# A change to a kernel

A Trainium2 kernel in raw Bass. Each change is traced through the code before it is run; then its result is given, and at the end why.

## The inputs

From the reference program:

~~~python
D_MODEL = 1024
BATCH = 1
SEQ = 512
DEPTH = 1
CHUNK = 64
N_LEFT_CHUNKS = 8
BAND = (N_LEFT_CHUNKS + 1) * CHUNK
D_MIX = D_MODEL
D_ATTN = D_MIX // 2
HEAD_DIM = 64
N_HEADS = D_ATTN // HEAD_DIM
D_POOL = D_MIX - D_ATTN
POOL_WINDOWS = (2, 4, 8, 16)
N_POOL_GROUPS = len(POOL_WINDOWS)
POOL_GROUP_DIM = D_POOL // N_POOL_GROUPS
REL_CLIP = 128
N_REL = 2 * REL_CLIP + 1
D_FF = 2816
D_IN = 3 * D_ATTN + D_POOL
EPS = 1e-6
NEG_INF = -1e30
N_DIFF_HEADS = 4
DIFF_HEAD_DIM = 64
DIFF_V_DIM = 2 * DIFF_HEAD_DIM
DIFF_WIDTH = N_DIFF_HEADS * DIFF_V_DIM
N_MLSTM_HEADS = 4
MLSTM_QK_DIM = 64
MLSTM_V_DIM = 128
MLSTM_WIDTH = N_MLSTM_HEADS * MLSTM_V_DIM
MIX_WIDTH = DIFF_WIDTH + MLSTM_WIDTH
CONV_WIDTH = 4
Q_BLOCK = 128
D_FF_2 = 4 * D_MODEL
ROPE_THETA = 10000.0
IN_WIDTH = sum(IN_SIZES)
IN_OFFSETS = tuple(int(o) for o in np.cumsum(IN_SIZES)[:-1])
CONV_CH = 2 * N_MLSTM_HEADS * MLSTM_QK_DIM
_drawn_inputs = setup_inputs
def setup_inputs(seed=0):
    out = dict(first_inputs(seed))
    for name, value in second_inputs(seed + 1).items():
        if name != "x":
            out[name + "_2"] = value
    return out
def setup_inputs(seed=0):
    import zlib
    import numpy as np
    out = dict(_drawn_inputs(seed))
    spreads = {}
    factors = {'q_norm': 4.405, 'k_norm': 4.821, 'conv_b_2': 8.0, 'b_igate_2': 8.0, 'lambda_k2_2': 6.17}
    for name, (base, spread) in spreads.items():
        noise = np.random.default_rng([zlib.crc32(name.encode()), seed]).standard_normal(out[name].shape)
        drawn = base * np.exp(spread * noise) if base else spread * noise
        out[name] = __import__('jax').numpy.asarray(drawn.astype(out[name].dtype))
    for name, factor in factors.items():
        out[name] = (out[name] * factor).astype(out[name].dtype)
    return out
~~~

## The kernel

This version passes the check below. Parts that the changes do not touch are left out, as marked.

~~~python
from contextlib import ExitStack
import numpy as np
import concourse.bass as bass
# ... lines 4 to 9 stand in the diff
S = 512
TT = S // P
D = 1024
DT = D // P
# ... lines 14 to 27 left out
C_IDENT, C_FLIP, C_SWAP, C_HSUM, C_ONES, C_MASKT, C_CAUSAL = (128 * i for i in range(7))
# ... lines 29 to 31 left out
C_POOL = C_SEL4 + 512
C_ALL = C_POOL + 64
def shape_constants():
    c = np.zeros((P, C_ALL + 2 * S), np.float32)
# ... lines 36 to 44 left out
    c[:, C_ONES:C_ONES + P] = 1.0
# ... lines 46 to 52 left out
    c[:, C_ALL:C_ALL + S] = np.cos(ang)
    c[:, C_ALL + S:] = np.sin(ang) * np.where(p % 64 < 32, -1.0, 1.0)[:, None]
# ... lines 55 to 58 left out
def numbered(sizes):
    first, n = {}, 0
    for name, size in sizes:
        first[name] = n
        n += size
    return first, n
FT = FF // P
FT2 = FF2 // P
BLK, NBLK = numbered([
# ... lines 68 to 72 left out
RES, NRES = numbered([
    ("input", 8),
    ("f1_up0", 2 * HALF), ("f1_dn0", DT), ("f1_up1", 2 * (FT - HALF)), ("f1_dn1", DT),
    ("qk", 8), ("v", 4), ("u", 4), ("poolw", 4), ("out1", 8),
    ("f2_up0", 2 * HALF), ("f2_dn0", DT), ("f2_up1", 2 * (FT - HALF)), ("f2_dn1", DT),
    ("gate", 1), ("dqk", 8), ("dv", 4), ("mqk", 4), ("mo", 4), ("mv", 4), ("out2", 8),
    ("f3_up0", HALF), ("f3_dn0", DT), ("f3_up1", HALF), ("f3_dn1", DT), ("final", 8)])
# ... lines 80 to 88 stand in the diff
    with ExitStack() as ctx:
        def sb(name, shape, dt=F32, stack=ctx):
            return stack.enter_context(nc.sbuf_tensor(name, shape, dt))
        def sem(name):
            return ctx.enter_context(nc.semaphore(name))
        x = sb("x", [P, DT, S])
        part = []
# ... lines 96 to 106 left out
        const = sb("const", [P, C_ALL])
# ... lines 108 to 111 left out
        diag = sb("diag", [P, TT, P])
        sq = sb("sq", [P, 2, S])
        sq_sum = sb("sq_sum", [P, 2, S])
# ... lines 115 to 120 stand in the diff
        pool_gain = sb("pool_gain", [P, 4])
        far = sb("far", [P, HEADS])
        conv_w = sb("conv_w", [P, CONV, 4])
# ... lines 124 to 132 left out
        with ExitStack() as s:
            ff_z = sb("ff_z", [P, 2, S], F32, s)
            ff_u = sb("ff_u", [P, 2, S], F32, s)
            ff_s = sb("ff_s", [P, 2, S], F32, s)
            ff_t = sb("ff_t", [P, 2, S], F32, s)
            y_tmp = sb("y_tmp", [P, 2, S], F32, s)
        with ExitStack() as s:
# ... lines 140 to 146 left out
            with ExitStack() as s2:
# ... lines 148 to 150 left out
                bias = sb("bias", [P, 2, S], F32, s2)
# ... lines 152 to 183 left out
        x_tok = over[2][:, 0:8, :].rearrange("p a b -> p (a b)").rearrange("p (t d) -> p t d", t=TT)
# ... lines 185 to 195 left out
        def turned_keys(h, k, low):
            first = 6 * k + 1 if h % 2 == 0 else 5 * (3 - k)
            return turned[:, low, first:first + TT - k, :].rearrange("p b n -> p (b n)")
# ... lines 199 to 205 stand in the diff
        w_hi, w_lo, w_used = sem("w_hi"), sem("w_lo"), sem("w_used")
        acc_ready, acc_free = sem("acc_ready"), sem("acc_free")
        x_new, xt_hi, xt_lo = sem("x_new"), sem("xt_hi"), sem("xt_lo")
        sq_ready, sq_added = sem("sq_ready"), sem("sq_added")
        stat_ready, std_ready, rcol_ready, diag_ready = sem("stat_ready"), sem("std_ready"), sem("rcol_ready"), sem("diag_ready")
        bc_ready, rstd_ready = sem("bc_ready"), sem("rstd_ready")
        z_ready, s_ready, t_ready, hid_hi, hid_done = sem("z_ready"), sem("s_ready"), sem("t_ready"), sem("hid_hi"), sem("hid_done")
        ev_hi = sem("ev_hi")
        v1 = sem("dve_step")
        pool_step = sem("pool_step")
        gate_in, gain_in, lam_made, lam_summed = sem("gate_in"), sem("gain_in"), sem("lam_products_ready"), sem("lam_summed")
        x_unit, pads_zero = sem("x_unit_ready"), sem("pads_zero")
# ... lines 218 to 221 left out
        CI = lambda c, n=P, rows=P: const[0:rows, c:c + n]
# ... lines 223 to 245 left out
        def fetch(sp, b, src, it=None, step=0, width=P):
# ... lines 247 to 251 left out
            nk = src.shape[1]
            sp.dma_start(dst[:, 0:nk, :], src).then_inc(landed[b % RING], 16)
        def first_blocks(sp):
            for q, m in enumerate(("ffn1_w_gate", "ffn1_w_up")):
                fetch(sp, q, w_dram[m][:, :, 0:P])
        def sp_up(sp, name, mats, ht0, tiles):
            per = RING // len(mats)
            def turn(it):
                q = 0
                for j in range(per):
                    for m in mats:
# ... lines 263 to 266 left out
                        if it is None:
                            src = w_dram[m][:, :, (ht0 + j) * P:(ht0 + j + 1) * P]
                        else:
                            src = w_dram[m][:, :, bass.ds(it * (per * P) + (ht0 + j) * P, P)]
                        fetch(sp, b, src, it, RING)
# ... lines 272 to 292 left out
        out_stored, x_spilled, x_returned, y_final = sem("out_stored"), sem("x_spilled"), sem("x_returned"), sem("out_tile_ready")
        x_spill = [nc.dram_tensor(f"x_spill{i}", [P, DT, S], F32).ap() for i in range(2)]
        rel_pad_dram = nc.dram_tensor("rel_padded_rows", [HEADS, 384], F32).ap()
        y_sq, h_stat, h_std, h_rec, h_bc, qk_full_ready, qk_hi, qk_lo = (sem(n) for n in (
            "head_sq_ready", "head_stat_added", "head_std_ready", "head_rstd_ready", "head_bc_ready",
            "qk_full_ready", "qk_hi_ready", "qk_lo_ready"))
        h_turned, h_rows_hi, h_rows_lo = sem("head_rstd_turned"), sem("head_rows_hi"), sem("head_rows_lo")
        e_rturned, e_rows_hi, e_rows_lo = sem("d_rstd_turned"), sem("d_rows_hi"), sem("d_rows_lo")
        m_rturned, m_rows_hi, m_rows_lo = sem("m_rstd_turned"), sem("m_rows_hi"), sem("m_rows_lo")
        select_made, select4_made = sem("head_select_made"), sem("select4_made")
        b_mm, b_done = sem("bias_product"), sem("bias_ready")
        a_score, a_biased, a_exp, a_prob, a_turned, a_thi, a_tlo, a_out, a_ohi, a_olo = (sem(n) for n in (
            "scores_ready", "scores_biased", "exp_ready", "probs_ready", "probs_turned", "turned_hi",
            "turned_lo", "head_out_ready", "head_out_hi", "head_out_lo"))
        pool_done, pd_hi, pd_lo = sem("pooled"), sem("pooled_hi"), sem("pooled_lo")
        x_scaled = sem("x_scaled")
        g_abs, g_exp, g_ln, g_rows, g_turn, g_cols = (sem(n) for n in (
            "gate_abs", "gate_exp", "gate_ln", "gate_rows_ready", "gate_turned", "gate_cols_ready"))
        rope_in_sem = sem("rope_tables_in")
        rows_filled = sem("rows_filled")
        r_perm, r_cos = sem("rope_swapped"), sem("rope_cos_ready")
        r_full, r_hi, r_lo = sem("rope_ready"), sem("rope_hi"), sem("rope_lo")
        e_score, e_biased, e_exp, e_prob, e_turned, e_thi, e_tlo, e_out, e_sq, e_copied, e_stat, e_std, e_rec, e_bc, e_full, e_hi, e_lo = (
            sem("d_" + n) for n in ("scores_ready", "scores_masked", "exp_ready", "probs_ready", "probs_turned",
                                    "turned_hi", "turned_lo", "out_ready", "sq_ready", "out_copied", "stat_added",
                                    "std_ready", "rstd_ready", "bc_ready", "normed", "normed_hi", "normed_lo"))
        c_sum, c_act, c_hi, c_lo, mo_z, mo_sig = (sem(n) for n in (
            "conv_ready", "conv_silu", "conv_hi", "conv_lo", "gate_o_ready", "gate_o_sigmoid"))
        m_bc, m_score, m_diag, m_exp, m_prod, m_phi, m_plo, m_pv, m_egr, m_nsq, m_ncp, m_dn, m_dsq, m_sqs, m_stat, m_std, m_rec, m_bcr, m_norm, m_hi, m_lo = (
            sem("m_" + n) for n in ("rows_spread", "scores_ready", "diag_ready", "exp_ready", "weights_ready",
                                    "weights_hi", "weights_lo", "values_added", "exp_g_ready", "num_sq_ready",
                                    "num_copied", "den_ready", "den_sq_ready", "sq_sum_ready", "stat_added",
                                    "std_ready", "rstd_ready", "bc_ready", "normed", "normed_hi", "normed_lo"))
        block = ctx.enter_context(nc.Block())
        @block.sync
        def _(sp):
            sp.dma_start(const[:, 0:P], t["const"][:, 0:P]).then_inc(ident_in, 16)
# ... lines 330 to 338 stand in the diff
            sp_cols(sp, "qk", "w_in", 8, 0)
            sp_rows(sp, "v", "w_in", S * 2)
            sp_cols(sp, "u", "w_in", 4, S * 3)
# ... lines 342 to 344 left out
            sp.dma_start(const[:, C_COS:C_COS + 2 * S], t["const"][:, C_ALL:]).then_inc(rope_in_sem, 16)
# ... lines 346 to 372 left out
        def _(act):
            def load(dst, src):
                SMALL.append(1)
                with nc.allow_non_contiguous_dma("small vectors, once"):
                    act.dma_start(dst, src).then_inc(small_in, 16)
# ... lines 378 to 382 left out
            smalls = [(gains[:, i + 1, :], column(t[n][0])) for i, n in enumerate(GAINS[1:])]
            smalls += [(qk_gain[64 * half:64 * half + 64, i:i + 1], t[n].rearrange("a d -> d a"))
                       for i, n in enumerate(("q_norm", "k_norm")) for half in range(2)]
# ... lines 386 to 391 left out
            smalls += [(lam_in[0:64, i:i + 1], t[n].rearrange("a d -> d a"))
                       for i, n in enumerate(("lambda_q1_2", "lambda_k1_2", "lambda_q2_2", "lambda_k2_2"))]
            smalls += [(diff_gain[:], t["diff_norm_2"].rearrange("a d -> d a")),
                       (mlstm_gain[:], t["mlstm_norm_2"][0].rearrange("h d -> d h"))]
            def load_smalls(n):
                for dst, src in smalls[4 * n:4 * n + 4]:
                    load(dst, src)
# ... lines 399 to 401 left out
            def split_hi(b, it=None, step=0):
                if it is None:
                    if b >= NBLK:
                        return
                    act.wait_ge(landed[b % RING], 16 * (b // RING + 1))
                    if b >= RING:
                        act.wait_ge(w_used, b - RING + 1)
                    if b == BLK["gate"]:
                        act.wait_ge(gate_in, 16)
                else:
                    act.wait_ge(landed[b % RING], it * (16 * step // RING) + 16 * (b // RING + 1))
                    act.wait_ge(w_used, it * step + (b - RING + 1))
                for piece in block_parts(b, it):
                    last = act.copy(piece(w_high[b % RING]), piece(w_raw[b % RING]))
                last.then_inc(w_hi, 1)
            def residual(sqk, n, g, dst):
                act.activation(dst[:, n, :], x[:, n, :], ACT.Identity, scale=gains[:, g, n:n + 1]).then_inc(xt_hi, 1)
                if sqk is not None:
                    square(sqk + n, x[:, n, :])
            def square(i, src, scale=1.0):
                if i >= 2:
# ... lines 423 to 428 stand in the diff
                act.wait_ge(bc_ready, SPREAD[name] + 1 + extra)
                act.copy(dst[:], bank[5][:]).then_inc(rstd_ready, 1)
            def up(name, dst, gated, head=None):
                per = 2 if gated else 4
                tiles = FT - HALF if (gated and name.endswith("1")) else HALF
                def turn(it):
                    for j in range(per):
                        c = HID[name] + j
                        val = lambda n: n if it is None else it * per + n
                        def nxt(q):
                            b = BLK[name] + q + AHEAD
                            split_hi(b) if it is None else split_hi(b, it, RING)
                        idx = j if it is None else it * per + j
                        if gated:
                            nxt(2 * j)
                            act.wait_ge(z_ready, val(c + 1))
                            act.activation(ff_s[:, j % 2, :], ff_z[:, j % 2, :], ACT.Silu).then_inc(s_ready, 1)
                            nxt(2 * j + 1)
                            act.wait_ge(t_ready, val(c + 1))
                        else:
                            if it is not None or j > 1:
                                nxt(j)
                            act.wait_ge(acc_free, val(RES[name] + j + 1))
                            if c >= 2:
                                act.wait_ge(hid_done, val(c - 1))
                            act.activation(ff_t[:, j % 2, :], ff_z[:, j % 2, :], ACT.Square).then_inc(t_ready, 1)
                            act.wait_ge(t_ready, val(c + 1))
                        act.copy(dst[:, bass.ds(idx, 1), :] if it is not None else dst[:, idx, :],
                                 ff_t[:, j % 2, :]).then_inc(hid_hi, 1)
                if head is not None:
                    head()
                    turn(None)
                with act.Fori(0 if head is None else 1, tiles // per) as it:
                    turn(it)
            def down(name, blocks, each=None):
                for n in range(DT):
                    for q in range(blocks):
                        split_hi(BLK[name] + n * blocks + q + AHEAD)
                    if each is not None:
                        each(n)
            def head(name):
                def run():
                    norm_std(name)
                    norm_copy(name, rstd)
# ... lines 473 to 484 stand in the diff
                down(f"f{f}_dn0", 2, load_smalls if f == 1 else None)
                up(f"f{f}_up1", hid, True)
                def each(n):
# ... lines 488 to 490 left out
                    if f == 1:
                        residual(SQ["m1"], n, 1, part[0])
                    else:
                        square(SQ["m2"] + 2 * n, y_tmp[:, n % 2, :])
                        act.wait_ge(x_new, n + 1)
                        residual(None, n, 4, part[0])
                        square(SQ["m2"] + 2 * n + 1, x[:, n, :])
                down(f"f{f}_dn1", 1, each)
# ... lines 499 to 504 stand in the diff
                if i == 0:
                    head("m1")()
                act.wait_ge(acc_free, RES["qk"] + i + 1)
                if i >= 2:
                    act.wait_ge(h_stat, i - 1)
                act.activation(head_sq[:, i % 2, :], qk_raw[:, i, :], ACT.Square).then_inc(y_sq, 1)
            for i in range(3):
                split_hi(BLK["v"] + i + AHEAD)
            act.wait_ge(h_stat, 8)
            act.activation(head_std[:], bank[4][:, 0:TT * 2 * HEADS], ACT.Sqrt, scale=1.0 / 64, bias=eps_col[:]).then_inc(h_std, 1)
# ... lines 515 to 517 left out
            for i in range(8):
                if i == 2:
                    split_hi(BLK["v"] + 3 + AHEAD)
                act.wait_ge(qk_full_ready, i + 1)
                act.copy(part[1][:, i, :], qk_full[:, i % 2, :]).then_inc(qk_hi, 1)
            for i in range(TT):
                act.wait_ge(acc_ready, RES["v"] + i + 1)
                act.activation(part[2][:, i, :], bank[(RES["v"] + i) % BANKS][:], ACT.Identity,
                               scale=r_col[:, i:i + 1]).then_inc(ev_hi, 1)
            def toeplitz(h):
                if h >= 2:
                    act.wait_ge(b_mm, h - 1)
                src = rel_pad_dram[h:h + 1, 1:2].copy()
                src = bass.AP(src.tensor, src.offset, [[1, P], [128, 2], [1, P]])
                act.dma_start(toep[:, h % 2, :, :], src).then_inc(toep_in[h % 2], 16)
# ... lines 533 to 536 left out
            def a_expo(u):
# ... lines 538 to 542 left out
                act.activation(a_p[:, u % 3, 0:n], a_s[:, u % 2, 0:n], ACT.Exp, scale=-1.0,
                               bias=a_min[:, u:u + 1], accum_out=a_sum[:, u:u + 1]).then_inc(a_exp, 1)
# ... lines 545 to 558 left out
            for u in range(4 * HEADS + 8):
                if u < 4 * HEADS and u % 8 == 4:
                    split_hi(BLK["u"] + u // 8 + AHEAD)
# ... lines 562 to 572 left out
            split_hi(BLK["poolw"] + AHEAD)
            for g in range(4):
                act.wait_ge(acc_ready, RES["poolw"] + g + 1)
                act.activation(part[1][:, 4 + g, :], bank[(RES["poolw"] + g) % BANKS][:], ACT.Identity,
                               scale=pool_gain[:, g:g + 1]).then_inc(ev_hi, 1)
            for n in range(DT):
                split_hi(BLK["out1"] + n + AHEAD)
                act.wait_ge(acc_free, RES["out1"] + n + 1)
                residual(SQ["f2"], n, 2, part[0])
# ... lines 582 to 587 left out
            split_hi(BLK["gate"] + AHEAD)
            split_hi(BLK["dqk"] + AHEAD)
            act.copy(select4[:], const[0:36, C_SEL4:C_SEL4 + TT * P]).then_inc(select4_made, 1)
            norm_std("m2")
            act.wait_ge(rcol_ready, 1)
            act.activation(std_col[:, TT:2 * TT], r_col[:, 3 * TT:4 * TT], ACT.Sqrt, scale=1.0 / D, bias=eps_col[:]).then_inc(std_ready, 1)
# ... lines 594 to 596 left out
            act.activation(scan[:, 2, :], scan[:, 1, :], ACT.Abs, bias=gate_b[0:MH, 1:2]).then_inc(g_abs, 1)
            act.wait_ge(g_abs, 1)
            act.activation(scan[:, 2, 0:S], scan[:, 2, 0:S], ACT.Exp, scale=-1.0).then_inc(g_exp, 1)
            act.wait_ge(g_exp, 1)
            act.activation(scan[:, 2, 0:S], scan[:, 2, 0:S], ACT.Ln, bias=1.0).then_inc(g_ln, 1)
# ... lines 602 to 611 left out
            for i in range(TT):
                act.wait_ge(acc_ready, RES["dv"] + i + 1)
                act.activation(part[2][:, i, :], bank[(RES["dv"] + i) % BANKS][:], ACT.Identity,
                               scale=r_col[:, TT + i:TT + i + 1]).then_inc(ev_hi, 1)
            def d_expo(u):
# ... lines 617 to 620 left out
                act.activation(d_p[:, u % 6, 0:n], d_s[:, u % 2, 0:n], ACT.Exp, scale=-1.0,
                               bias=d_min[:, u:u + 1], accum_out=d_sum[:, u:u + 1]).then_inc(e_exp, 1)
            def d_square(h):
# ... lines 624 to 626 left out
                act.activation(sq[:, h % 2, :], bank[h % 2][:], ACT.Square).then_inc(e_sq, 1)
# ... lines 628 to 638 left out
            act.activation(head_std[:, 0:TT * DH], bank[2][:, 0:TT * DH], ACT.Sqrt, scale=1.0 / P, bias=eps_col[:]).then_inc(e_std, 1)
# ... lines 640 to 646 left out
            for i in range(4):
                act.wait_ge(c_act, i + 1)
                act.activation(part[1][:, 8 + i, :], c_acc[:, i, :], ACT.Copy, scale=0.125 if i < 2 else 1.0).then_inc(c_hi, 1)
# ... lines 650 to 655 left out
            for i in range(TT):
                act.wait_ge(acc_ready, RES["mv"] + i + 1)
                act.activation(part[2][:, i, :], bank[(RES["mv"] + i) % BANKS][:], ACT.Identity,
                               scale=r_col[:, TT + i:TT + i + 1]).then_inc(ev_hi, 1)
# ... lines 660 to 674 left out
            def m_head(h):
# ... lines 676 to 682 left out
                act.activation(m_sq, bank[h % 2][:], ACT.Square, scale=float(P) ** -0.5).then_inc(m_nsq, 1)
            def m_den_square(h):
                act.wait_ge(m_dn, h + 1)
                act.activation(m_den, m_den, ACT.Square, scale=(EPS / P) ** 0.5).then_inc(m_dsq, 1)
# ... lines 687 to 699 left out
            act.activation(head_std[:, 0:TT * MH], bank[7][:, 0:TT * MH], ACT.Sqrt).then_inc(m_std, 1)
# ... lines 701 to 736 left out
        def _(dve):
# ... lines 738 to 742 left out
            def split_lo(b, it=None, step=0):
                if it is None:
                    if b >= NBLK:
                        return
                    dve.wait_ge(w_hi, b + 1)
                else:
                    dve.wait_ge(w_hi, it * step + (b + 1))
                for piece in block_parts(b, it):
                    last = dve.tensor_tensor(piece(w_low[b % RING]), piece(w_raw[b % RING]), piece(w_high[b % RING]).bitcast(F32),
                                             ALU.subtract)
                last.then_inc(w_lo, 1)
# ... lines 754 to 760 left out
            def norm_spread(col, n_diag):
                if n_diag > 0:
                    dve.wait_ge(bc_ready, n_diag)
                for i in range(TT):
                    last = dve.tensor_scalar(diag[:, i, :], CI(C_IDENT), r_col[:, col + i:col + i + 1], None, ALU.mult)
                last.then_inc(diag_ready, 1)
            def norm(name):
                dve.wait_ge(std_ready, SPREAD[name] + 1)
                link(dve.reciprocal(r_col[:, 0:TT], std_col[:, 0:TT]))
                norm_spread(0, SPREAD[name])
                dve.wait_ge(rstd_ready, SPREAD[name] + 1)
            def up(name, dst, gated, head=None):
                per = 2 if gated else 4
                tiles = FT - HALF if (gated and name.endswith("1")) else HALF
                def turn(it):
                    for j in range(per):
                        c = HID[name] + j
                        val = lambda n: n if it is None else it * per + n
                        rval = lambda n: n if it is None else it * BANKS + n
                        def nxt(q):
                            b = BLK[name] + q + AHEAD
                            split_lo(b) if it is None else split_lo(b, it, RING)
                        idx = j if it is None else it * per + j
                        place = dst[:, idx, :] if it is None else dst[:, bass.ds(idx, 1), :]
                        if gated:
                            r = RES[name] + 2 * j
                            dve.wait_ge(acc_ready, rval(r + 1))
                            dve.tensor_tensor(ff_z[:, j % 2, :], bank[r % BANKS][:], rstd[:], ALU.mult).then_inc(z_ready, 1)
                            nxt(2 * j)
                            dve.wait_ge(acc_ready, rval(r + 2))
                            dve.tensor_tensor(ff_u[:, j % 2, :], bank[(r + 1) % BANKS][:], rstd[:], ALU.mult).then_inc(acc_free, 2)
                            dve.wait_ge(acc_free, rval(r + 2))
                            dve.wait_ge(s_ready, val(c + 1))
                            dve.tensor_tensor(ff_t[:, j % 2, :], ff_s[:, j % 2, :], ff_u[:, j % 2, :], ALU.mult).then_inc(t_ready, 1)
                            nxt(2 * j + 1)
                        else:
                            r = RES[name] + j
                            if it is not None or j > 1:
                                nxt(j)
                            dve.wait_ge(acc_ready, rval(r + 1))
                            dve.scalar_tensor_tensor(ff_z[:, j % 2, :], bank[r % BANKS][:], 0.0, rstd[:],
                                                     ALU.max, ALU.mult).then_inc(acc_free, 1)
                        dve.wait_ge(hid_hi, val(c + 1))
                        dve.tensor_tensor(low_of(dst, place, idx, it), ff_t[:, j % 2, :], place.bitcast(F32), ALU.subtract).then_inc(hid_done, 1)
                low_of = lambda d, place, idx, it: part[2][:, idx, :] if it is None else part[2][:, bass.ds(idx, 1), :]
                if head is not None:
                    head()
                    turn(None)
                with dve.Fori(0 if head is None else 1, tiles // per) as it:
                    turn(it)
            def down(name, blocks, each):
                for n in range(DT):
                    r = RES[name] + n
                    b = BLK[name] + n * blocks + AHEAD
                    if blocks == 2:
                        split_lo(b)
                    acc = result(r)
                    each(n, acc)
                    split_lo(b + blocks - 1)
            def add_half(n, acc):
                dve.scalar_tensor_tensor(x[:, n, :], acc[:], 0.5, x[:, n, :], ALU.mult, ALU.add).then_inc(acc_free, 1)
            dve.memset(eps_col[:], EPS).then_inc(consts_made, 1)
            dve.memset(r_col[:], 0.0).then_inc(consts_made, 1)
            for n in range(DT):
                acc = result(RES["input"] + n)
# ... lines 826 to 836 stand in the diff
                for i in range(2):
                    last = dve.tensor_tensor(lam_pr[0:64, i:i + 1], lam_in[0:64, 2 * i:2 * i + 1],
                                             lam_in[0:64, 2 * i + 1:2 * i + 2], ALU.mult)
                last.then_inc(lam_made, 1)
# ... lines 841 to 843 left out
            def lam_finish():
                dve.wait_ge(ev_hi, 2)
                link(dve.tensor_tensor(neg_lam[:], lam_ex[:, 1:2], lam_ex[:, 0:1], ALU.subtract))
                link(dve.tensor_scalar(neg_lam[:], neg_lam[:], -LAM_INIT, None, ALU.add))
            def ffn(f, hid):
                up(f"f{f}_up0", hid, True, lambda: norm(f"f{f}"))
                down(f"f{f}_dn0", 2, add_half)
                up(f"f{f}_up1", hid, True)
                if f == 1:
                    small_products()
                def one(n, acc):
                    add_half(n, acc)
                    residual_lo("m1", n, 1, part[0])
                def two(n, acc):
                    dve.scalar_tensor_tensor(y_tmp[:, n % 2, :], acc[:], 0.5, x[:, n, :], ALU.mult, ALU.add).then_inc(acc_free, 1)
                    dve.wait_ge(acc_free, RES["f2_dn1"] + n + 1)
                    dve.tensor_scalar(x[:, n, :], y_tmp[:, n % 2, :], gains[:, 3, n:n + 1], None, ALU.mult).then_inc(x_new, 1)
                    residual_lo("m2", n, 4, part[0])
                down(f"f{f}_dn1", 1, one if f == 1 else two)
            ffn(1, part[1])
            split_lo(BLK["qk"] + AHEAD)
            norm("m1")
# ... lines 866 to 869 left out
            for i in range(8):
                acc = result(RES["qk"] + i)
                dve.tensor_tensor(qk_raw[:, i, :], acc[:], rstd[:], ALU.mult).then_inc(acc_free, 1)
                if i > 0:
                    split_lo(BLK["qk"] + i + AHEAD)
            def values_lo(name, col, seen):
                for i in range(TT):
                    acc = result(RES[name] + i)
                    dve.wait_ge(ev_hi, seen + i + 1)
# ... lines 879 to 884 stand in the diff
            dve.wait_ge(h_std, 1)
            dve.reciprocal(head_rstd[:], head_std[:]).then_inc(h_rec, 1)
            dve.wait_ge(h_rows_hi, 1)
# ... lines 888 to 893 left out
            for i in range(8):
                if i == 2:
                    split_lo(BLK["v"] + 3 + AHEAD)
# ... lines 897 to 905 left out
            def a_bias(h):
                dve.wait_ge(b_mm, h + 1)
                o = bias[:, h % 2, :]
                dve.tensor_scalar(o[:, 0:256], const[:, C_ONES:C_ONES + 1].broadcast_to([P, 256]), far[:, h:h + 1], None, ALU.mult)
                dve.tensor_copy(o[0:64, 256:448], bank[2][0:64, 0:192])
                dve.tensor_copy(o[64:128, 256:512], bank[2][64:128, 0:256]).then_inc(b_done, 1)
            def a_min_of(u):
# ... lines 913 to 919 left out
                dve.tensor_tensor_reduce(out=a_s[:, u % 2, 0:n], in0=bank[4 + u % 2][:, 0:n],
                                         in1=bias[:, h % 2, S - n:S], scale=1.0, scalar=3e38, op0=ALU.add,
                                         op1=ALU.min, accum_out=a_min[:, u:u + 1]).then_inc(a_biased, 1)
# ... lines 923 to 942 left out
            for s_ in range(2):
                link(dve.memset(bias[0:64, s_, 448:512], BIG))
            for h in range(2):
                a_bias(h)
            for u in range(4 * HEADS + 8):
# ... lines 948 to 959 left out
                if u < 4 * HEADS and u % 8 == 4:
                    split_lo(BLK["u"] + u // 8 + AHEAD)
# ... lines 962 to 966 left out
            split_lo(BLK["poolw"] + AHEAD)
# ... lines 968 to 972 left out
            for n in range(DT):
                acc = result(RES["out1"] + n)
                dve.tensor_tensor(x[:, n, :], acc[:], x[:, n, :], ALU.add).then_inc(acc_free, 1)
# ... lines 976 to 983 left out
            dve.wait_ge(std_ready, SPREAD["m2"] + 1)
# ... lines 985 to 987 left out
            dve.wait_ge(std_ready, SPREAD["m2"] + 2)
# ... lines 989 to 992 left out
            dve.wait_ge(rstd_ready, SPREAD["m2"] + 1)
# ... lines 994 to 1022 left out
            def rope_sum(i):
# ... lines 1024 to 1026 left out
                dve.tensor_tensor(rope_c[:, i % 2, :], rope_c[:, i % 2, :], rope_s[:, i % 2, :], ALU.add).then_inc(r_full, 1)
# ... lines 1028 to 1047 left out
            def d_min_of(u):
# ... lines 1049 to 1052 left out
                dve.tensor_tensor_reduce(out=d_s[:, u % 2, 0:n], in0=bank[4 + u % 2][:, 0:n],
                                         in1=d_mask[:, S - n:S], scale=1.0, scalar=3e38, op0=ALU.add,
                                         op1=ALU.min, accum_out=d_min[:, u:u + 1]).then_inc(e_biased, 1)
            def d_combine(w):
# ... lines 1057 to 1062 left out
                dve.scalar_tensor_tensor(p0, p1, d_lam[:, w % 16:w % 16 + 1], p0, ALU.mult, ALU.add).then_inc(e_prob, 1)
# ... lines 1064 to 1098 left out
            def rstd_rows_lo(src, hi_sem, lo_sem):
                dve.wait_ge(hi_sem, 1)
                dve.tensor_tensor(rstd_rows[32:32 + MH, :], src[0:MH, :], rstd_rows[0:MH, :].bitcast(F32), ALU.subtract).then_inc(lo_sem, 1)
# ... lines 1102 to 1116 left out
            def m_diag_of(h):
                dve.wait_ge(m_bc, 2 * h + 1)
                dve.tensor_tensor(m_dm[:], bank[2][:].rearrange("p (k n) -> p k n", n=P),
                                  const[:, C_MASKT:C_MASKT + P].rearrange("p (a n) -> p a n", a=1).broadcast_to([P, TT, P]),
                                  ALU.add).then_inc(m_diag, 1)
# ... lines 1122 to 1140 left out
            def m_sum(h):
                dve.wait_ge(m_nsq, h + 1)
                dve.wait_ge(m_dsq, h + 1)
                dve.tensor_tensor(m_sq, m_sq, m_den, ALU.add).then_inc(m_sqs, 1)
            m_diag_of(0)
            for u in range(MH * TT + 4):
# ... lines 1147 to 1152 left out
                if u in (3, 6, 9):
                    split_lo(BLK["out2"] + u // 3 - 1)
# ... lines 1155 to 1171 left out
            for n in range(DT):
                if n > 0:
                    split_lo(BLK["out2"] + n + AHEAD)
                acc = result(RES["out2"] + n)
                dve.tensor_copy(mixed[:, n, :], acc[:]).then_inc(acc_free, 1)
            split_lo(BLK["f3_up0"] + 2)
            norm("post1")
            for n in range(DT):
# ... lines 1180 to 1182 left out
                dve.tensor_tensor(x[:, n, :], x[:, n, :], mixed[:, n, :], ALU.add).then_inc(x_new, 1)
                if n >= 1:
                    residual_lo("f3", n - 1, 6, part[1])
            residual_lo("f3", DT - 1, 6, part[1])
            split_lo(BLK["f3_up0"] + 3)
            up("f3_up0", part[0], False, lambda: norm("f3"))
# ... lines 1189 to 1193 left out
            up("f3_up1", part[0], False)
            down("f3_dn1", 2, lambda n, acc: dve.tensor_tensor(x[:, n, :], acc[:], x[:, n, :], ALU.add).then_inc(acc_free, 1))
            norm("post2")
            dve.wait_ge(x_returned, 32)
            for n in range(DT):
                link(dve.scalar_tensor_tensor(x[:, n, :], x[:, n, :], gains[:, 7, n:n + 1], rstd[:], ALU.mult, ALU.mult))
                dve.tensor_tensor(x[:, n, :], x[:, n, :], x_back[:, n, :], ALU.add).then_inc(x_new, 1)
        @block.gpsimd
        def _(pool):
# ... lines 1203 to 1207 left out
            def add_square(i, which, first):
# ... lines 1209 to 1211 left out
                else:
                    pool.wait_ge(sq_added, i)
                    pool.tensor_tensor(sq_sum[:, which, :], sq_sum[:, which, :], sq[:, i % 2, :], ALU.add).then_inc(sq_added, 1)
            def sum_squares(name):
                if NORM[name]:
# ... lines 1217 to 1224 stand in the diff
                src = u_pad[:, g, :]
                for k in range(g + 1):
                    dst = win[:, k % 2, :]
                    link(pool.tensor_tensor(dst[:, PAD:], src[:, PAD:], src[:, PAD - 2 ** k:PAD - 2 ** k + S], ALU.add))
                    src = dst
                link(pool.tensor_tensor(src[:, PAD:2 * PAD], src[:, PAD:2 * PAD], const[:, C_POOL + 16 * g:C_POOL + 16 * (g + 1)], ALU.mult))
                link(pool.tensor_scalar(src[:, PAD:], src[:, PAD:], 0.5 ** (g + 1), None, ALU.mult))
                pool.tensor_tensor(u_pad[:, g, PAD:], src[:, PAD:], u_pad[:, g, PAD:], ALU.subtract).then_inc(pool_done, 1)
                pool.wait_ge(pool_done, g + 1)
            sum_squares("f2")
            pool.wait_ge(stat_ready, NORM["m2"])
            for n in range(DT):
                for which in range(2):
                    add_square(SQ["m2"] + 2 * n + which, which, n == 0)
            pool.wait_ge(rope_in_sem, 16)
            for i in range(8):
# ... lines 1241 to 1243 left out
                pool.tensor_tensor(rope_c[:, i % 2, :], rope_y[:, i % 4, :], const[:, C_COS:C_COS + S], ALU.mult).then_inc(r_cos, 1)
            pool.wait_ge(rstd_ready, SPREAD["m2"] + 2)
            pool.wait_ge(x_returned, 16)
            pool.wait_ge(stat_ready, NORM["post1"])
            for n in range(DT):
                pool.tensor_tensor(x[:, n, :], x[:, n, :], rstd_fin[:], ALU.mult).then_inc(x_unit, 1)
                add_square(SQ["post1"] + n, 0, n == 0)
            sum_squares("f3")
            sum_squares("post2")
        @block.tensor
        def _(pe):
            def parts(region, k):
                return part[region][:, k, :], part[region][:, 8 + k, :]
# ... lines 1257 to 1265 stand in the diff
                                       const[:, C_ONES:C_ONES + 1], start=True, stop=True)
                mm.then_inc(stat_ready, 1)
            def norm_spread(name, extra=0):
                n = SPREAD[name] + extra
                pe.wait_ge(diag_ready, n + 1)
                if n > 0:
                    pe.wait_ge(rstd_ready, n)
                for i in range(TT):
                    mm = pe.matmul(bank[5][:, i * P:(i + 1) * P], CI(C_ONES), diag[:, i, :], start=True, stop=True)
                mm.then_inc(bc_ready, 1)
            def tile(b, r, src, k0=0, nk=8, skip=0, start=True, stop=True, need=None, m=P):
                hi, lo = w_tiles(b)
                for k in range(nk):
                    if need is not None:
                        need(k0 + k)
                    x_hi, x_lo = src(k0 + k)
# ... lines 1282 to 1284 left out
            def side_by_side(name, tiles, k, src, need=None, very_first=False):
                if need is not None:
                    need(k)
                x_hi, x_lo = src(k)
# ... lines 1289 to 1296 left out
                    if k == DT - 1:
                        finish(mm)
            def up(name, src, gated, gen=None, after=()):
                tiles = 2 * (FT - HALF if name.endswith("1") else HALF) if gated else HALF
# ... lines 1301 to 1307 stand in the diff
                    for q in range(side, RING):
                        b, r = BLK[name] + q, RES[name] + q
                        block_ready(pe, b, it, RING)
                        free_bank(pe, r, it, RING)
                        finish(tile(b, r, src, need=(lambda k: after[1]() if k == 4 else None) if it is None and q == side else None))
                if gen is not None:
                    turn(None)
                with pe.Fori(0 if gen is None else 1, tiles // RING) as it:
                    turn(it)
# ... lines 1317 to 1334 left out
            def columns(name, n, src, after=None, need=None, first=0, within=None):
                for i in range(first, n):
                    block_ready(pe, BLK[name] + i)
                    free_bank(pe, RES[name] + i)
                    finish(tile(BLK[name] + i, RES[name] + i, src, need=need if i == 0 else within if i == 1 else None))
# ... lines 1340 to 1358 left out
            pe.wait_ge(ident_in, 16)
            for n in range(DT):
                if n % 2 == 0:
                    pe.wait_ge(x_in[n // 2], 16)
                free_bank(pe, RES["input"] + n)
                for i in range(TT):
                    mm = pe.transpose(bank[(RES["input"] + n) % BANKS][:, i * P:(i + 1) * P],
                                      x_tok[:, i, n * P:(n + 1) * P], CI(C_IDENT))
                finish(mm)
            def lam_sum():
                pe.wait_ge(lam_made, 1)
                pe.matmul(bank[5][:, 0:2], const[0:64, C_ONES:C_ONES + P], lam_pr[0:64, :], start=True, stop=True).then_inc(lam_summed, 1)
            def norm_steps(name):
                return (lambda: norm_stat(name), lambda: norm_spread(name))
            def ffn(f, region, hid):
                src = lambda k: parts(region, k)
                up(f"f{f}_up0", src, True, f"f{f}", norm_steps(f"f{f}"))
                down(f"f{f}_dn0", 2, hid, HID[f"f{f}_up0"], HALF)
                up(f"f{f}_up1", src, True)
                down(f"f{f}_dn1", 1, hid, HID[f"f{f}_up1"], FT - HALF)
            ffn(1, 0, 1)
            def head_stat(i):
                pe.wait_ge(y_sq, i + 1)
                for t_ in range(TT):
                    c = 2 * HEADS * t_ + 2 * i
                    mm = pe.matmul(bank[4][:, c:c + 2], head_sq[:, i % 2, t_ * P:(t_ + 1) * P], const[:, C_HSUM:C_HSUM + 2],
                                   start=True, stop=True)
                mm.then_inc(h_stat, 1)
            def turn_rstd(dst, n, ready, done):
                pe.wait_ge(ready, 1)
                for t_ in range(TT):
                    mm = pe.transpose(dst[0:n, t_ * P:(t_ + 1) * P], head_rstd[:, n * t_:n * (t_ + 1)], CI(C_IDENT))
# ... lines 1391 to 1396 stand in the diff
            lam_sum()
            x_in1 = lambda k: parts(0, k)
            columns("qk", 8, x_in1, after_qk, need=lambda k: pe.wait_ge(xt_lo, GEN["m1"] + k + 1),
                    within=lambda k: norm_spread("m1") if k == 4 else None)
# ... lines 1401 to 1414 left out
            def side_steps(name, first, last, src):
                for step in range(first, last):
# ... lines 1417 to 1422 left out
                    x_hi, x_lo = src(k)
# ... lines 1424 to 1492 left out
            finish(tile(BLK["gate"], RES["gate"], x_in2, need=lambda k: pe.wait_ge(xt_lo, GEN["m2"] + k + 1), m=36))
# ... lines 1494 to 1504 left out
            def after_dv(j):
                for i in ((5, ), (6,), (7,), (), (), (), (), ())[j]:
                    swap_halves(i)
                if j == 2:
                    pe.wait_ge(g_rows, 1)
                    pe.wait_ge(rstd_ready, SPREAD["m2"] + 2)
# ... lines 1511 to 1638 left out
            src = lambda k: parts(1, k)
# ... lines 1640 to 1669 left out
~~~

## The check

Each version is built for the chip and then run in the instruction-level simulator with its race detector on. The run must end, and the outputs must be finite and agree with the reference within bounds. A version can fail by a data race, a semaphore race, a deadlock, NaN or inf, wrong values, a read of memory that it has not written, or a refusal by the build. The simulator fills memory that was never written with NaN and refuses most reads of bytes that still belong to an earlier tile. The race detector takes semaphore waits and drains, with what follows from them, as order. Queue order serves between TensorE's matmuls and transposes, except in the row-tile case below; on another engine it does not order a compute instruction's write after an earlier compute instruction's read, whatever the distance. It also counts as data races, when nothing orders them, two engines on one PSUM bank and 32-partition quadrant, reads included; two matmuls from different row tiles of one tiling mode into one bank and quadrant; and two Pool instructions in which different Q7 cores both read or both write the same 16 partitions, the cores being counted from each operand's start partition. A wait on an engine's compute instruction covers its earlier compute instructions. Most reads of SBUF or PSUM bytes last written under another tensor's name are refused, padding included.

## Change 1, to the kernel above

~~~diff
--- before.py
+++ after.py
@@ -4,6 +4,7 @@
 from concourse import mybir
 ALU = mybir.AluOpType
 ACT = mybir.ActivationFunctionType
+AX = mybir.AxisListType.X
 F32 = mybir.dt.float32
 F32R = mybir.dt.float32r
 P = 128
@@ -80,9 +81,9 @@
 HID, NHID = numbered([("f1_up0", HALF), ("f1_up1", FT - HALF), ("f2_up0", HALF), ("f2_up1", FT - HALF),
                       ("f3_up0", HALF), ("f3_up1", HALF)])
 GEN, _ = numbered([("f1", 8), ("m1", 8), ("f2", 8), ("m2", 8), ("f3", 8)])
-SQ, _ = numbered([("f1", 8), ("m1", 8), ("f2", 8), ("m2", 16), ("post1", 8), ("f3", 8), ("post2", 8)])
+SQ, _ = numbered([("m1", 8), ("f2", 8), ("m2", 16), ("post1", 8), ("f3", 8), ("post2", 8)])
 SPREAD, _ = numbered([("f1", 1), ("m1", 1), ("f2", 1), ("m2", 2), ("post1", 1), ("f3", 1), ("post2", 1)])
-NORM = {n: i for i, n in enumerate(["f1", "m1", "f2", "m2", "post1", "f3", "post2"])}
+NORM = {n: i for i, n in enumerate(["m1", "f2", "m2", "post1", "f3", "post2"])}
 GAINS = ["ffn1_norm", "mix_norm", "ffn2_norm", "final_norm", "norm_mix_pre_2", "norm_mix_post_2",
          "norm_mlp_pre_2", "norm_mlp_post_2"]
 def build(nc, t):
@@ -115,6 +116,8 @@
         std_col = sb("std_col", [P, 2 * TT])
         r_col = sb("r_col", [P, 4 * TT])
         eps_col = sb("eps_col", [P, 1])
+        x_ss = sb("x_ss", [P, TT, 4])
+        x_ss_sum = sb("x_ss_sum", [P, TT])
         head_std = sb("head_std", [P, TT * 2 * HEADS])
         head_rstd = sb("head_rstd", [P, TT * 2 * HEADS])
         qk_gain = sb("qk_gain", [P, 2])
@@ -199,7 +202,8 @@
         bank = [ctx.enter_context(nc.psum_tensor(f"bank{i}", [P, S], F32)) for i in range(8)]
         landed = [sem(f"landed{r}") for r in range(RING)]
         x_in = [sem(f"x_in{c}") for c in range(4)]
-        ident_in, const_in = sem("ident_in"), sem("const_in")
+        ident_in, ones_in, const_in = sem("ident_in"), sem("ones_in"), sem("const_in")
+        x_sq, x_ss_ready = sem("x_chunk_squared"), sem("x_squares_summed")
         small_in, rel_in, toep_in = sem("small_in"), sem("rel_in"), [sem("toep_in0"), sem("toep_in1")]
         rel_padded, rel_stored = sem("rel_padded"), sem("rel_stored")
         consts_made, small_made = sem("consts_made"), sem("small_made")
@@ -330,9 +334,12 @@
             for c in range(4):
                 cols = slice(2 * P * c, 2 * P * (c + 1))
                 sp.dma_start(x_tok[:, :, cols], t["x"][0].rearrange("(t p) d -> p t d", p=P)[:, :, cols]).then_inc(x_in[c], 16)
-            first_blocks(sp)
-            sp.dma_start(const[:, P:C_ALL], t["const"][:, P:C_ALL]).then_inc(const_in, 16)
+                if c == 0:
+                    first_blocks(sp)
+            sp.dma_start(const[:, C_ONES:C_ONES + P], t["const"][:, C_ONES:C_ONES + P]).then_inc(ones_in, 16)
             sp_up(sp, "f1_up0", ("ffn1_w_gate", "ffn1_w_up"), 0, HALF)
+            sp.dma_start(const[:, P:C_ONES], t["const"][:, P:C_ONES]).then_inc(const_in, 16)
+            sp.dma_start(const[:, C_ONES + P:C_ALL], t["const"][:, C_ONES + P:C_ALL]).then_inc(const_in, 16)
             sp_down(sp, "f1_dn0", "ffn1_w_down", 0, HALF)
             sp_up(sp, "f1_up1", ("ffn1_w_gate", "ffn1_w_up"), HALF, FT - HALF)
             sp_down(sp, "f1_dn1", "ffn1_w_down", HALF, FT - HALF)
@@ -423,6 +430,10 @@
                     act.wait_ge(sq_added, i - 1)
                 act.activation(sq[:, i % 2, :], src, ACT.Square, scale=scale).then_inc(sq_ready, 1)
             def norm_std(name):
+                if name == "f1":
+                    act.wait_ge(x_ss_ready, 1)
+                    act.activation(std_col[:, 0:TT], x_ss_sum[:], ACT.Sqrt, scale=1.0 / D, bias=eps_col[:]).then_inc(std_ready, 1)
+                    return
                 act.wait_ge(stat_ready, NORM[name] + 1)
                 act.activation(std_col[:, 0:TT], bank[4][:, 0:TT], ACT.Sqrt, scale=1.0 / D, bias=eps_col[:]).then_inc(std_ready, 1)
             def norm_copy(name, dst, extra=0):
@@ -473,12 +484,19 @@
                 return run
             act.wait_ge(consts_made, 2)
             act.wait_ge(gain_in, 16)
+            squares = (ff_z, ff_u, ff_s, ff_t)
             for n in range(DT):
                 act.wait_ge(acc_free, RES["input"] + n + 1)
-                residual(SQ["f1"], n, 0, part[0])
-                if n in (2, 4):
-                    split_hi(n // 2 - 1)
-            act.wait_ge(const_in, 16)
+                residual(None, n, 0, part[0])
+                if n % 2 == 1:
+                    c = n // 2
+                    act.wait_ge(x_in[c], 16)
+                    for t_ in range(TT):
+                        act.activation(squares[t_][:].rearrange("p a b -> p (a b)")[:, 2 * P * c:2 * P * (c + 1)],
+                                       x_tok[:, t_, 2 * P * c:2 * P * (c + 1)], ACT.Square, accum_out=x_ss[:, t_, c:c + 1]).then_inc(x_sq, 1)
+                if n in (1, 3):
+                    split_hi(n // 2)
+            act.wait_ge(ones_in, 16)
             act.copy(ones_r[:], CI(C_ONES)).then_inc(ev_hi, 1)
             def ffn(f, hid):
                 up(f"f{f}_up0", hid, True, head(f"f{f}"))
@@ -499,6 +517,7 @@
             ffn(1, part[1])
             act.wait_ge(lam_summed, 1)
             act.activation(lam_ex[:], bank[5][:, 0:2], ACT.Exp).then_inc(ev_hi, 1)
+            act.wait_ge(const_in, 32)
             act.copy(head_select[:], const[0:48, C_HROW:C_HROW + 2 * S]).then_inc(select_made, 1)
             for i in range(8):
                 split_hi(BLK["qk"] + i + AHEAD)
@@ -826,11 +845,13 @@
                 dve.tensor_copy(x[:, n, :], acc[:]).then_inc(acc_free, 1)
                 if n >= 1:
                     residual_lo("f1", n - 1, 0, part[0])
-                if n in (4, 6):
-                    split_lo(n // 2 - 2)
+                if n in (2, 4):
+                    split_lo(n // 2 - 1)
             residual_lo("f1", DT - 1, 0, part[0])
+            dve.wait_ge(x_sq, 4 * TT)
+            dve.tensor_reduce(x_ss_sum[:], x_ss[:], AX, ALU.add).then_inc(x_ss_ready, 1)
             dve.wait_ge(rel_in, 16)
-            dve.wait_ge(const_in, 16)
+            dve.wait_ge(ones_in, 16)
             dve.tensor_scalar(rel_rows[:, 257:384], CI(C_ONES, 127, HEADS), rel_rows[:, 256:257], None, ALU.mult).then_inc(rel_padded, 1)
             def small_products():
                 dve.wait_ge(small_in, 16 * len(SMALL))
@@ -879,6 +900,7 @@
                     dve.scalar_tensor_tensor(part[2][:, 4 + i, :], acc[:], r_col[:, col + i:col + i + 1],
                                              part[2][:, i, :].bitcast(F32), ALU.mult, ALU.subtract).then_inc(acc_free, 1)
             lam_finish()
+            dve.wait_ge(const_in, 32)
             dve.tensor_copy(head_rows[:], const[0:48, C_HROW:C_HROW + S]).then_inc(select_made, 1)
             for i in range(3):
                 split_lo(BLK["v"] + i + AHEAD)
@@ -1217,8 +1239,8 @@
                     pool.wait_ge(stat_ready, NORM[name])
                 for n in range(DT):
                     add_square(SQ[name] + n, 0, n == 0)
-            sum_squares("f1")
             sum_squares("m1")
+            pool.wait_ge(const_in, 32)
             for g in range(4):
                 pool.wait_ge(acc_free, RES["u"] + g + 1)
                 pool.wait_ge(pads_zero, 1)
@@ -1257,9 +1279,10 @@
             def finish(mm):
                 mm.then_inc(acc_ready, 1)
             def norm_stat(name, sums=1):
+                if name == "f1":
+                    pe.wait_ge(ones_in, 16)
+                    return
                 pe.wait_ge(sq_added, SQ[name] + DT * sums)
-                if name == "f1":
-                    pe.wait_ge(const_in, 16)
                 for s_ in range(sums):
                     for i in range(TT):
                         mm = pe.matmul(bank[4][:, s_ * TT + i:s_ * TT + i + 1], sq_sum[:, s_, i * P:(i + 1) * P],
@@ -1301,7 +1324,7 @@
                 def turn(it):
                     side = 0
                     if it is None:
-                        side = 1 if gated else 3
+                        side = 2 if BLK[name] == 0 else 1 if gated else 3
                         for k in range(DT):
                             side_by_side(name, side, k, src, lambda k: pe.wait_ge(xt_lo, GEN[gen] + k + 1), BLK[name] == 0)
                         after[0]()
@@ -1391,6 +1414,7 @@
                 mm.then_inc(done, 1)
             def after_qk(i):
                 if i == 0:
+                    pe.wait_ge(const_in, 32)
                     norm_stat("m1")
                 if i >= 3:
                     head_stat(i - 3)
~~~

### Trace

1. The hunks, in order.
   - Imports: `AX` is added.
   - Tables: `SQ` and `NORM` lose "f1". `SQ["m1"]` becomes 0, `NORM` runs m1 0, f2 1, m2 2, post1 3.
   - SBUF: `x_ss` [P,4,4] and `x_ss_sum` [P,4] are added, 80 bytes per partition of data.
   - Semaphores: `ones_in`, `x_sq`, `x_ss_ready` are added.
   - SP: `first_blocks` moves behind x chunk 0. The constants go as one ones DMA (`ones_in`) and two others (`const_in`, total 32).
   - ACT `norm_std`: "f1" reads `x_ss_sum`, not bank 4.
   - ACT prologue: squares of `x_tok` go into `ff_z, ff_u, ff_s, ff_t` with `accum_out`. Splits 0 and 1 move to n = 1 and 3.
   - ACT, DVE, Pool, PE: waits for `const_in` 32 before the later constants.
   - DVE prologue: `split_lo` moves to n = 2 and 4, and a `tensor_reduce` makes `x_ss_sum`.
   - Pool: `sum_squares("f1")` is removed.
   - PE `norm_stat`: "f1" waits for `ones_in` and returns.
   - PE `up`: `side` becomes 2 where `BLK[name] == 0`.
   - PE `after_qk`: one wait is added at i = 0.

2. Counts after dropping "f1". The PE no longer increments `stat_ready` for f1, so m1 gives 1, f2 gives 2, m2 gives 3, and post1 gives 4. ACT waits for `NORM[name] + 1`, which is 1 for m1 and 2 for f2. Pool waits for `NORM["m2"]` = 2 before it overwrites `sq_sum`, which covers the reads of m1 and f2. `sq_added` likewise starts at 0, with m1 as its first user, and the PE waits for `SQ["m1"] + 8` = 8. These agree.

3. Is the constant split complete? `C_ONES` is 512. The DMAs cover 0:128, 512:640, 128:512 and 640:`C_ALL`, with no gap and no overlap. Two DMAs share `const_in`, but every printed wait asks for 32, the full sum, so no partial count serves. The ones are read by ACT, DVE and PE behind `ones_in` 16. DVE's identity read is covered: PE waited for `ident_in` before the transposes, and DVE waited for their `acc_ready`.

4. Squares scratch. For n = 1, 3, 5, 7, c is 0 to 3. Each t_ writes 256 columns from 256c in its own ff tensor, so the 16 outputs are disjoint. The source `x_tok[:, t_, 256c:256c+256]` landed under `x_in[c]`, waited for at 16. `x_sq` ends at 16. DVE waits for `4 * TT` = 16 before the reduce, and so before any later DVE write to `ff_z`, `ff_u`, `ff_t` or to `part[2]`, whose bytes `x_tok` appears to use. ACT's later `ff_s` write waits for `z_ready`, which lies behind that DVE wait. The ordering closes.

5. The sum of squares. Each `accum_out` is one [P,1] cell, x_ss[:, t_, c]. The reduction over the last axis gives [P,4] fp32, in SBUF on VectorE along the free axis, which the Trainium skill's VectorE page allows. ACT reads it after `x_ss_ready` 1, with `eps_col` covered by `consts_made` 2. The layout matches: token t_*128+p at column t_, as `norm_spread` expects. The positional order of `tensor_reduce` cannot be judged from the printed lines.

6. Prologue loops between ACT and DVE. ACT at n = 1 needs the second input `acc_free`, then runs `split_hi(0)`. DVE gives that increment at its n = 1 and asks for `w_hi` 1 only at n = 2. At n = 3 ACT runs `split_hi(1)`. DVE needs `w_hi` 2 at n = 4, after its own n = 3 copy. No cycle here. After the prologue, `w_hi` = 2 and `w_lo` = 2: blocks 0 and 1 only are split.

7. The PE's first trip of `f1_up0` with `side = 2`. `RING` is 4: gated `per` on ACT is 2, and `per = RING // len(mats)` with two mats on SP; a turn also makes four results while `rval` steps by `BANKS`. The eight k steps of `side_by_side` serve q = 0 and 1, whose blocks are split. `after[0]()` is `norm_stat("f1")`, which needs only `ones_in`. Then `for q in range(side, RING)` starts at q = 2 with `block_ready(pe, b, it, RING)` for b = 2.
   `norm_spread` is `after[1]`, called only from the `need` of `tile` at `k == 4` and `q == side`. With side 2 it is therefore called inside the tile of block 2. In the version before, it was inside the tile of block 1.

8. Who splits block 2? `AHEAD` must be 2. On DVE, the out2 loop ends with `split_lo(BLK["out2"] + 7 + AHEAD)`; out2 uses one block per n, and the next splits are `f3_up0 + 2` and `+ 3`. That gives f3_up0 + 1 as the last of the loop, so AHEAD = 2. Block 2 is `nxt(0)` in turn(None) of the gated `up`, on both engines.
   On ACT, `up` runs `head()` before `turn(None)`. `head` is `norm_std(name)` and `norm_copy(name, rstd)`. The latter has `act.wait_ge(bc_ready, SPREAD[name] + 1 + extra)`, here `bc_ready` >= 1, before `rstd_ready` is incremented.
   On DVE, `head()` is `norm("f1")`, ending with `dve.wait_ge(rstd_ready, SPREAD[name] + 1)`, also before its `nxt(0)`.

9. Does anything else supply `bc_ready` 1 or block 2? The printed increment of `bc_ready` is in the PE's `norm_spread`. Other calls, such as m1's in `columns`, come later in PE program order. ACT's remaining prologue is the `ones_r` copy, with no split. DVE's is the reduce and `rel_rows`, with no split. Hence:
   - PE at q = 2 waits for block 2, that is the third `w_lo`.
   - DVE's third `w_lo` needs ACT's third `w_hi` and its own pass through `rstd_ready` 1.
   - ACT's `rstd_ready`, and its third `w_hi` behind it, need `bc_ready` 1.
   - `bc_ready` 1 needs the PE to be at k = 4 of the tile of block 2.
   
   The cycle is closed. The body of `block_ready` is left out, but it stands before a tile that reads the `w_high`/`w_low` slot 2, and those halves do not yet exist at that point.

10. Why do the other uses not lock? f2 has side 1, so its spread rides on block 1, already split by the AHEAD of 2. f3 has side 3, but `f3_up0 + 2` and `+ 3` are split before its `up`, and its `nxt` starts only at j > 1. Only the new f1 case puts the spread on a block beyond the two prepared.

11. Weighing. The counts, the constants and the scratch reuse all close. The cycle in steps 7 to 9 does not depend on timing, comes in the first feed-forward turn, and no printed access before it is unordered. The unseen argument order of `tensor_reduce` leaves a small chance of a refusal. The forecast is a deadlock of PE, ACT and DVE.

Verdict before the run: it deadlocks (chance of passing: 4 in 100).

### Result

The version deadlocked.

~~~text
DeadlockException: Deadlock detected!
simulate(): machine quiescent with 14 timeline(s) still parked — deadlock:
  Core 0: PE waits for DVE, DVE waits for ACT, ACT waits for PE.
  The program has branches, so an instruction said to be still to come may never run.
  Core 0: PE is stuck at I-5240 (EventSemaphore, just before kernel.py:228): w_lo (Sem122) is 2 and must be >= 3. DVE I-2628 (TensorTensor, kernel.py:770) would add 1, but comes 2 instructions after I-2625, where DVE is stuck; 171 more instructions would add to it.
  Core 0: DVE is stuck at I-2625 (EventSemaphore, just before kernel.py:807): rstd_ready (Sem136) is 0 and must be >= 1. ACT I-721 (TensorCopy, kernel.py:441) would ad
~~~

## Trying a fix

Steps 7 to 9 found this: PE's `w_lo` 2 of 3 is the wait for block 2, and DVE's `rstd_ready` 0 of 1 is `norm("f1")`. The message is cut within DVE's entry. The repair here is to issue f1's spread before block 2's wait while `side` stays 2.

~~~diff
--- before.py
+++ after.py
@@ -1329,9 +1329,11 @@
                             side_by_side(name, side, k, src, lambda k: pe.wait_ge(xt_lo, GEN[gen] + k + 1), BLK[name] == 0)
                         after[0]()
+                        if side == 2:
+                            after[1]()
                     for q in range(side, RING):
                         b, r = BLK[name] + q, RES[name] + q
                         block_ready(pe, b, it, RING)
                         free_bank(pe, r, it, RING)
-                        finish(tile(b, r, src, need=(lambda k: after[1]() if k == 4 else None) if it is None and q == side else None))
+                        finish(tile(b, r, src, need=(lambda k: after[1]() if k == 4 else None) if it is None and q == side and side != 2 else None))
                 if gen is not None:
                     turn(None)
~~~

The spread now needs only `ones_in` and `diag_ready` 1, and DVE gives the latter from ACT's `std_ready` without block 2. Then `bc_ready`, `rstd_ready` and the splits of block 2 can follow. The second edit keeps the spread to one call, so its counts hold; f2 and f3 are unchanged. The deadlock may still hide a later race over the split constants or the renumbered tables, but the printed waits agree, so a pass is likely. Chance of passing: 84 in 100.

The patched version passed the check.

The run confirms that with f1's spread issued ahead of block 2 the program ends with values in bounds; it was not run on a chip. The patch cures the fault and keeps `side = 2`. The first four k steps of a tile no longer stand between `after[0]()` and f1's spread; at `side` 2 that tile would be block 2, not yet split. The two edits were tested only together.

## Why change 1 failed

The rule comes from the code: each engine's stream meets its waits in program order, so a step that others wait for may sit only behind blocks prepared without it. Before the change `side` was 1 for f1, and the spread rode on block 1, which the prologue had split. A chip would hang too, since the Trainium skill's page "Debugging Trainium Hangs" names an unsatisfiable set of semaphore waits as a cause of hangs (not run).

The trace in hindsight. The forecast was right. Step 9 decided it by joining step 7 (the spread rides in block 2's tile) to step 8 (block 2 is split only after both heads). Step 8 derived `AHEAD` = 2 from the out2 loop, its definition being left out; the count at which the PE stuck agrees. Step 9 placed the wait in the left-out body of `block_ready`, and the message shows the PE stuck on a wait for a third low half, at a line that is also left out. Step 4 rested on "appears to use" for the bytes of `x_tok`, and step 5 left the argument order of `tensor_reduce` open. The build went through and the patched version keeps both and passes, so the check accepts them.

To carry over. When a change widens how many blocks run before a step that other engines wait for, count the blocks prepared before that wait, and check that the step's call does not sit behind a block prepared only after it.
